# A change to a kernel

A Trainium2 kernel in raw Bass. Each change is traced through the code before it is run; then its result is given, and at the end why.

## The inputs

From the reference program:

~~~python
D_MODEL = 1024
BATCH = 1
SEQ = 256
DEPTH = 2
GRID_W = 64
CTX_LEN = 256
W_CONV = D_MODEL
W_LRU = D_MODEL
W_EVEN = W_CONV + W_LRU
N_LRU_HEADS = 8
LRU_HEAD_DIM = W_LRU // N_LRU_HEADS
CONV_WIDTH = 31
CONV_PAD = (15, 15)
SHORT_CONV_WIDTH = 4
SHORT_CONV_PAD = (2, 1)
LRU_C = 8.0
W_POOL = 2 * D_MODEL
POOL_WINDOWS = (2, 4, 8, 16)
N_POOL_GROUPS = len(POOL_WINDOWS)
POOL_GROUP_DIM = W_POOL // N_POOL_GROUPS
N_EVEN = (DEPTH + 1) // 2
N_ODD = DEPTH // 2
RMS_EPS = 1e-6
LN_EPS = 1e-5
DEPTH_2 = 1
A_HEADS = 4
A_DK = 128
A_DV = 128
A_KW = A_HEADS * A_DK
A_VW = A_HEADS * A_DV
A_CHUNK = 64
B_GROUPS = 4
B_GW = 128
B_W = B_GROUPS * B_GW
B_CHUNK = 2 * GRID_W
D_FF = -(-8 * D_MODEL // (3 * 256)) * 256
N_MOD = 6
EPS = 1e-6
CTX_STATE_COLS = 2 * A_KW + A_VW
IN_COLS = 3 * A_KW + 2 * A_VW + 2 * B_W + 2 * D_MODEL
_drawn_inputs = setup_inputs
def setup_inputs(seed=0):
    out = dict(first_inputs(seed))
    for name, value in second_inputs(seed + 1).items():
        if name != "x":
            out[name + "_2"] = value
    return out
def setup_inputs(seed=0):
    import zlib
    import numpy as np
    out = dict(_drawn_inputs(seed))
    spreads = {}
    factors = {'ev_conv_b': 8.0,
     'ev_ln_g': 5.793,
     'ev_ln_b': 21.59,
     'ev_b_r': 40.606,
     'ev_b_i': 21.451,
     'od_scale': 3.235,
     'ctx_2': 7.93,
     'c_ctx_2': 8.0,
     'b_mod_2': 5.358,
     'g_norm_a_2': 5.222,
     'ln_v_g_2': 8.0,
     'ln_v_b_2': 60.59,
     'b_s_2': 4.482}
    for name, (base, spread) in spreads.items():
        noise = np.random.default_rng([zlib.crc32(name.encode()), seed]).standard_normal(out[name].shape)
        drawn = base * np.exp(spread * noise) if base else spread * noise
        out[name] = __import__('jax').numpy.asarray(drawn.astype(out[name].dtype))
    for name, factor in factors.items():
        out[name] = (out[name] * factor).astype(out[name].dtype)
    return out
~~~

## The kernel

This version passes the check below. Parts that the changes do not touch are left out, as marked.

~~~python
from contextlib import ExitStack
import numpy as np
import concourse.bass as bass
from concourse import mybir
F32 = mybir.dt.float32
F32R = mybir.dt.float32r
I32 = mybir.dt.int32
ALU = mybir.AluOpType
ACT = mybir.ActivationFunctionType
P = 128
D = 1024
T = 256
KT = D // P
SLOTS = 4
# ... lines 15 to 20 left out
SCONV_TAPS = 4
SCONV_LEFT = 2
# ... lines 23 to 27 left out
FT = FF // P
PHASES = [
    ("xb", 2), ("vavg", 4), ("ga", 2), ("cv", 4), ("gb", 2), ("gates", 1), ("ya", 2), ("yb", 2),
    ("od_u", 4), ("od_g", 4), ("grp", 2), ("oda", 2), ("odb", 2),
    ("f", 2), ("i", 1), ("q", 1), ("uvo", 3), ("ga2", 2), ("gb2", 2), ("pab", 2), ("wo", 2), ("up", 11),
    ("dna", 2), ("dnb", 2), ("dnc", 2),
]
BASE, ROUNDS_OF = {}, {}
_n = 0
for _name, _rounds in PHASES:
# ... lines 38 to 44 stand in the diff
    ("norm_g", 16), ("mod_b", 48), ("ev_conv_w", 31 * 8), ("ev_conv_b", 8), ("ev_ln_g", 8), ("ev_ln_b", 8),
    ("ev_sconv_w", 32), ("ev_sconv_b", 8), ("ev_b_r", 16), ("ev_b_i", 16), ("ev_lam", 16), ("od_scale", 16),
    ("final_g", 8), ("b_mod_2", 48), ("g_mix_2", 8), ("g_ffn_2", 8), ("lb_gamma_2", 16), ("g_norm_a_2", 1),
# ... lines 48 to 55 left out
CONSTS = [("ident", P), ("ones", T), ("restart_f", T), ("restart_b", T), ("inv_count", len(WINDOWS) * GRID_W)]
CON = {}
# ... lines 58 to 62 left out
class Steps:
    def __init__(self, eng, sem):
        self.eng, self.sem, self.n = eng, sem, 0
    def do(self, ins):
        ins.then_inc(self.sem, 1)
        self.n = self.n + 1
        return self.n
    def sync(self, n=None):
        self.eng.wait_ge(self.sem, self.n if n is None else n)
# ... lines 72 to 77 left out
def build(nc, ins, out):
    with ExitStack() as ctx:
        base = nc.sbuf_base + (-nc.sbuf_base) % 32
        def at(name, kib, shape, dt=F32):
            return nc.alloc_sbuf_tensor_at(name, [P] + shape, dt, offset=base + int(kib * 1024))
        def sem(name):
            return ctx.enter_context(nc.semaphore(name))
        raw = [at(f"raw{j}", 4 * j, [8, P]) for j in range(SLOTS)]
        w_hi = [at(f"w_hi{j}", 16 + 4 * j, [8, P], F32R) for j in range(SLOTS)]
        w_lo = [at(f"w_lo{j}", 32 + 4 * j, [8, P], F32R) for j in range(SLOTS)]
        modw = [at(f"modw{j}", 48 + 4 * j, [D]) for j in range(MOD_SLOTS)]
        c_row = at("c_row", 64, [3, D])
# ... lines 90 to 92 left out
        mod = at("mod", 91, [MOD_TILES])
# ... lines 94 to 96 left out
        W = 94
        ident = con[:, CON["ident"]:CON["ident"] + P]
        ones = con[:, CON["ones"]:CON["ones"] + P]
        def col(name, n=0, k=1):
            return cols[:, COL[name] + n:COL[name] + n + k]
        used = [0]
        def columns(n):
# ... lines 104 to 110 stand in the diff
        u_lo = at("u_lo", W + 48, [KT, 2, T], F32R)
        XW = T + SCONV_TAPS
        xpad = at("xpad", W + 64, [KT, 2, XW])
# ... lines 114 to 154 left out
        sqc = at("sqc", W, [KT, T])
        sq2 = at("sq2", W + 48, [KT, T])
        t2 = at("t2", W + 56, [8, T])
        vr = at("vr", W + 64, [4, T])
        h2_hi = at("h2_hi", W + 68, [2, KT, T], F32R)
        h2_lo = at("h2_lo", W + 84, [2, KT, T], F32R)
        Lg = at("Lg", W, [2, HEADS, 2, T])
        Kk = at("Kk", W + 16, [2, HEADS, 2, T])
        V = at("V", W + 32, [HEADS, 2, T])
# ... lines 164 to 197 left out
        v4 = at("v4", W + 98, [2, T])
        sq5 = at("sq5", W, [KT, T])
# ... lines 200 to 206 stand in the diff
        ps_free = [sem(f"ps_free{j}") for j in range(SLOTS)]
        modw_in = [sem(f"modw_in{j}") for j in range(MOD_SLOTS)]
        modw_used = [sem(f"modw_used{j}") for j in range(MOD_SLOTS)]
        in_cc, in_con, in_x, in_ctx, in_crow = (sem(n) for n in ("in_cc", "in_con", "in_x", "in_ctx", "in_crow"))
# ... lines 211 to 218 left out
        crow_ready = sem("crow_ready")
        sq_ready = sem("sq_ready")
        stat_done = sem("stat_done")
# ... lines 222 to 227 stand in the diff
        lru_cols = sem("lru_cols")
        gates_pe = sem("gates_pe")
# ... lines 230 to 247 left out
        dve_step = sem("dve_step")
# ... lines 249 to 255 left out
        gate2, sc3, sh3, gate3 = columns(KT), columns(KT), columns(KT), columns(KT)
# ... lines 257 to 259 left out
        ccs = columns(2 * KT)
# ... lines 261 to 264 left out
        lb, oml, noml = (columns(2 * HEADS) for _ in range(3))
        block = ctx.enter_context(nc.Block())
        OPND, n = {}, 0
        for name, tiles in (("h0", 16), ("u", 8), ("cv", 4), ("ya", 8), ("yb", 8), ("h1", 8), ("d", 4), ("y", 8),
                            ("hc2", 8), ("h2", 8), ("oa", 1), ("ob", 1), ("m", 4), ("h3", 8), ("ff", FT)):
            OPND[name] = n
            n += tiles
        @block.sync
        def _(sp):
            sp.dma_start(ccs, ins["c_cols"]).then_inc(in_cc, 16)
            sp.dma_start(x[:], ins["xT"]).then_inc(in_x, 16)
# ... lines 276 to 283 stand in the diff
                sp.dma_start(c_row[:, n, :], ins["c_rows"][n:n + 1, :].partition_broadcast(P)).then_inc(in_crow, 16)
            def mod_group(g):
                for s in range(MOD_SLOTS):
                    if g:
                        sp.wait_ge(modw_used[s], g)
                    sp.dma_start(modw[s][:], ins["mod_w"][g * MOD_SLOTS + s]).then_inc(modw_in[s], 16)
            def rounds(first, end):
                with sp.Fori(first, end) as r:
# ... lines 292 to 333 stand in the diff
            sp.wait_ge(out_done, 16 * KT)
        @block.gpsimd
        def _(pool):
            with pool.Fori(0, ROUNDS) as r:
                for j in range(SLOTS):
                    pool.wait_ge(hi_ready[j], r + 1)
                    pool.tensor_tensor(w_lo[j][:], raw[j][:], w_hi[j][:].bitcast(F32),
# ... lines 341 to 353 stand in the diff
                    last = pe.matmul(bank[:, 0:width], ones, squares(k), start=(k == 0),
                                     stop=(k == tiles - 1))
                last.then_inc(stat_done, 1)
            def stream(name, hi, lo, width, opnds, tiles=KT, step=1, fill=None):
                def half(i, j, first=False):
                        pe.wait_ge(lo_ready[j], i + (BASE[name] + 1))
                        if not first:
                            pe.wait_ge(ps_free[j], i + BASE[name])
                        for k in range(tiles):
                            if j == 0 and opnds is not None:
                                pe.wait_ge(opnd, opnds + step * (k + 1))
                            pe.matmul(ps[j][:, 0:width], w_hi[j][:, k, :], hi(k), start=(k == 0), stop=False)
                            pe.matmul(ps[j][:, 0:width], w_hi[j][:, k, :], lo(k), start=False, stop=False)
                            last = pe.matmul(ps[j][:, 0:width], w_lo[j][:, k, :], hi(k), start=False,
                                             stop=(k == tiles - 1))
                        last.then_inc(pe_done[j], 1)
                peeled = 0
                if BASE[name] == 0:
                    peeled = 1
                    for j in range(SLOTS):
                        half(0, j, True)
                elif fill:
                    peeled = 1
                    fill(lambda j: half(0, j))
                with pe.Fori(peeled, ROUNDS_OF[name]) as i:
                    for j in range(SLOTS):
                        half(i, j)
            pe.wait_ge(in_con, 32)
# ... lines 382 to 388 stand in the diff
            stream("vavg", *own, T, None)
            stream("ga", *own, T, None)
            def taps(i, first=False, last_round=False):
                for j in range(SLOTS):
                    pe.wait_ge(lo_ready[j], i + (BASE["cv"] + 1))
                    if first:
                        pe.wait_ge(ps_free[j], BASE["cv"])
                        pe.wait_ge(opnd, OPND["cv"] + j + 1)
                    for k in range(8):
                        hi, lo = (a[:, j, bass.ds(i * 8 + k, T)] for a in (cv_hi, cv_lo))
                        pe.matmul(ps[j][:, 0:T], w_hi[j][:, k, :], hi, start=(first and k == 0), stop=False)
                        pe.matmul(ps[j][:, 0:T], w_hi[j][:, k, :], lo, start=False, stop=False)
                        last = pe.matmul(ps[j][:, 0:T], w_lo[j][:, k, :], hi, start=False,
                                         stop=(last_round and k == 7))
                    last.then_inc(pe_done[j], 1)
# ... lines 404 to 410 left out
            pe.wait_ge(opnd, OPND["u"] + KT)
            pe.wait_ge(var_ready, 3)
            def gates(j):
                pe.wait_ge(lo_ready[j], BASE["gates"] + 1)
                for e in range(2):
                    head = 2 * j + e
                    for b in range(4):
# ... lines 418 to 423 left out
                        last = pe.matmul(o, w_lo[j][:, k, :], u_hi[:, head, :, :], start=False, stop=True)
                        if e == 0 or b < 3:
                            last.then_inc(gates_pe, 1)
                    if e == 1:
                        last.then_inc(pe_done[j], 1)
# ... lines 429 to 440 left out
            def pair_stream(name, hi, lo, ready):
                with pe.Fori(0, ROUNDS_OF[name]) as i:
                    for j in range(SLOTS):
                        pe.wait_ge(lo_ready[j], i + (BASE[name] + 1))
                        pe.wait_ge(ps_free[j], i + BASE[name])
                        ready(i, j)
                        for e in range(2):
                            o = ps[j][:, e * T:(e + 1) * T]
                            for k in range(4):
                                pe.matmul(o, w_hi[j][:, 4 * e + k, :], hi(i, j, k), start=(k == 0), stop=False)
                                pe.matmul(o, w_hi[j][:, 4 * e + k, :], lo(i, j, k), start=False, stop=False)
                                last = pe.matmul(o, w_lo[j][:, 4 * e + k, :], hi(i, j, k), start=False, stop=(k == 3))
                        last.then_inc(pe_done[j], 1)
            pair_stream("grp", lambda i, j, k: d_hi[:, i * 8 + (4 * (j // 2) + k), :],
                        lambda i, j, k: d_lo[:, i * 8 + (4 * (j // 2) + k), :],
                        lambda i, j: pe.wait_ge(opnd, i * 2 + (OPND["d"] + 1 + j // 2)))
            stats(px[1], lambda k: sqc[:, k, :], 3 * KT)
# ... lines 458 to 468 stand in the diff
                    for h in range(HEADS):
                        if s == 0 and n == 0:
                            pe.wait_ge(ps_free[h], BASE["i"] + 1)
                        last = pe.transpose(px[2 * s + n][:, h * P:(h + 1) * P], V[:, h, s, n * P:(n + 1) * P], ident)
                    last.then_inc(hg_pe, 1)
            stream("q", *own2, T, None)
            stream("uvo", *own2, T, None)
            def direction(d):
                A, B, C = 4 + 4 * d, 9 * d, 0
                def keys(s):
                    for n in range(2):
                        pe.wait_ge(hg_act, 4 + 4 * d)
                        for h in range(2):
                            for tile in range(2):
                                last = pe.transpose(px[n][:, (2 * h + tile) * P:(2 * h + tile + 1) * P],
                                                    Kk[:, d, 2 * n + h, s, tile * P:(tile + 1) * P], ident)
                        last.then_inc(hg_pe, 1)
# ... lines 486 to 488 left out
                for h in range(HEADS):
                    for tile in range(2):
                        last = pe.matmul(px[0][:, h * P:(h + 1) * P], kdT[:, h, tile, :], vtok[:, 1, tile, h, :],
                                         start=(tile == 0), stop=(tile == 1))
                last.then_inc(hg_pe, 1)
# ... lines 494 to 497 left out
                for n, c in enumerate(order):
# ... lines 499 to 501 left out
                    for h in range(HEADS):
                        last = pe.matmul(px[n % 2][:, h * P:(h + 1) * P], kdT[rows, h, c // 2, :],
                                         vtok[rows, 0, c // 2, h, :], start=True, stop=True)
                    last.then_inc(hg_pe, 1)
                pe.wait_ge(hg_dve, B + 8)
                for h in range(HEADS):
                    for tile in range(2):
                        t = slice(tile * P, (tile + 1) * P)
                        r = 2 * (h % 2) + tile
                        last = pe.matmul(px[h // 2][:, r * P:(r + 1) * P], ki[:, h, t], qi[:, h, t], start=True,
                                         stop=True)
                last.then_inc(hg_pe, 1)
                pe.wait_ge(hg_dve, B + 9)
                for h in range(HEADS):
# ... lines 516 to 519 left out
                    for c in range(CHUNKS):
                        t = slice(c * CHUNK, (c + 1) * CHUNK)
                        o = px[2 + h // 2][:, (h % 2) * T + c * CHUNK:(h % 2) * T + (c + 1) * CHUNK]
                        last = pe.matmul(o, St[:, c, h, :], tq[:, h, t], start=False, stop=True,
                                         skip_group_check=True)
                last.then_inc(hg_pe, 1)
# ... lines 526 to 534 left out
            for n, src in ((0, v2), (1, vsq)):
                for g in range(HEADS):
                    last = pe.matmul(px[n][:, 0:T], ones, src[:, g, :], start=(g == 0), stop=(g == HEADS - 1))
                last.then_inc(sg_pe, 1)
            pe.wait_ge(sg_dve, 1)
            for c in range(2):
                for g in range(HEADS):
                    last = pe.transpose(px[c][:, g * P:(g + 1) * P], vn[:, g, c * P:(c + 1) * P], ident)
                last.then_inc(sg_pe, 1)
            pe.wait_ge(sg_act, 4)
            pe.wait_ge(in_sgu, 48)
            for g in range(HEADS):
                for c in range(2):
                    o = px[g // 2][:, (g % 2) * T + c * P:(g % 2) * T + (c + 1) * P]
                    pe.matmul(o, vt[:, c, g, :], wsT[:, g, :], start=True, stop=False)
                    last = pe.matmul(o, ones[0:1, :], bsr[0:1, g * P:(g + 1) * P], start=False, stop=True)
            last.then_inc(sg_pe, 1)
            def ab(part):
                return lambda i, j, k: ((oa_hi, oa_lo), (ob_hi, ob_lo))[j % 2][part][:, k, :]
            pair_stream("pab", ab(0), ab(1), lambda i, j: pe.wait_ge(opnd, OPND["oa"] + 1 + j % 2))
            pe.wait_ge(opnd, OPND["m"] + 4)
# ... lines 556 to 558 left out
            for name, k0, n in (("dna", 0, 8), ("dnb", 8, 8), ("dnc", 16, 6)):
                pe.wait_ge(opnd, OPND["ff"] + k0 + n)
# ... lines 561 to 563 left out
        def _(act):
            S = Steps(act, act_step)
            def hi(r, j):
                act.wait_ge(raw_in[j], (r + 1) * 16)
                act.activation(w_hi[j][:], raw[j][:], ACT.Copy).then_inc(hi_ready[j], 1)
            def phase(name, evac=None, last_round=False, first=0, end=None):
                n = (end or ROUNDS_OF[name]) - (1 if last_round else 0)
                if n > first:
                    with act.Fori(first, n) as i:
                        for j in range(SLOTS):
                            act.wait_ge(pe_done[j], i + (BASE[name] + 1))
# ... lines 575 to 577 left out
                if last_round:
                    for j in range(SLOTS):
                        act.wait_ge(pe_done[j], BASE[name] + n + 1)
# ... lines 581 to 583 left out
            act.activation(ccs, ccs, ACT.Silu).then_inc(cc_ready, 1)
# ... lines 585 to 591 left out
            act.wait_ge(softplus_in, 1)
            act.activation(lam_t[0], lam_t[0], ACT.Exp).then_inc(softplus_ex, 1)
# ... lines 594 to 601 stand in the diff
            for k in range(KT):
                for n, (src, w) in enumerate(((ctxT, 1), (sq0, 0))):
# ... lines 604 to 609 stand in the diff
                    act.activation(dst(k), src[:, k, :], ACT.Identity, bias=shift[:, k:k + 1]).then_inc(act_hi, 1)
            def xb(i, j):
                act.activation(xpad[:, i * SLOTS + j, :, SCONV_LEFT:SCONV_LEFT + T],
                               ps[j][:].rearrange("p (s t) -> p s t", s=2), ACT.Copy).then_inc(ps_free[j], 1)
            def vavg(dst, tile0):
                def evac(i, j):
                    tile = i * 2 + j // 2
                    if j % 2 == 0:
                        act.activation(dst[:, tile - tile0, CONV_LEFT:CONV_LEFT + T], ps[j][:, 0:T], ACT.Copy) \
                           .then_inc(ps_free[j], 1)
                    else:
                        act.activation(conv[:, tile, :], ps[j][:, 0:T], ACT.Sigmoid).then_inc(ps_free[j], 1)
                return evac
            def silu_to(dst):
                def evac(i, j):
                    act.activation(dst[:, i * SLOTS + j, :], ps[j][:, 0:T], ACT.Silu).then_inc(ps_free[j], 1)
# ... lines 626 to 629 left out
            act.wait_ge(opnd, OPND["u"] + KT)
            phase("ga", silu_to(ga))
            phase("cv", end=ROUNDS_OF["cv"] - 1)
            for j in range(SLOTS):
                act.wait_ge(pe_done[j], BASE["cv"] + ROUNDS_OF["cv"])
# ... lines 635 to 646 left out
            for k in range(KT):
                act.wait_ge(ln_norm, k + 1)
                act.activation(conv[:, k, :], conv[:, k, :], ACT.Silu, scale=col("ev_ln_g", k),
                               bias=col("ev_ln_b", k)).then_inc(ln_silu, 1)
            phase("gb", silu_to(gb), first=1)
            def sigmoids(p):
                if p >= LB // 2:
                    act.wait_ge(lru_free, 2 * p - LB + 2)
                for head in (2 * p, 2 * p + 1):
                    for g in range(4):
                        if head % 2 and g == 3:
                            act.wait_ge(pe_done[p], BASE["gates"] + 1)
# ... lines 659 to 661 left out
                        act.activation(dst[:, head % LB, d, :], px[g][:, :], ACT.Sigmoid,
                                       bias=col(name, KT * d + head)).then_inc(gates_out, 1)
# ... lines 664 to 684 left out
            def ya_next(j):
                act.wait_ge(pe_done[j], BASE["ya"] + 1)
# ... lines 687 to 703 left out
            def phase_sq(name, dst, last_round=False):
                n = ROUNDS_OF[name] - (1 if last_round else 0)
                with act.Fori(0, n) as i:
                    for j in range(SLOTS):
                        act.wait_ge(pe_done[j], i + (BASE[name] + 1))
# ... lines 709 to 725 left out
            act.activation(c_row[:, 2, :], c_row[:, 2, :], ACT.Silu).then_inc(crow_ready, 1)
            def od_u(i, j):
# ... lines 728 to 742 left out
            for k in range(KT):
                act.wait_ge(x3_ready, k + 1)
                act.activation(sqc[:, k, :], x[:, k, :], ACT.Square).then_inc(sq_ready, 1)
# ... lines 746 to 758 left out
            for n in range(4):
                act.wait_ge(hg_pe, n + 1)
                act.activation(vtok[:, n // 2, n % 2, :, :], px[n][:].rearrange("p (h e) -> p h e", h=HEADS),
                               ACT.Copy).then_inc(hg_act, 1)
# ... lines 763 to 786 left out
            def q_evac(i, j):
                act.activation(q[:, j, :], ps[j][:, 0:T], ACT.Copy).then_inc(ps_free[j], 1)
            phase("q", q_evac)
            exps(0)
            for n, (dst, func) in enumerate(((u2, ACT.Gelu_apprx_tanh), (v2, ACT.Gelu_apprx_tanh), (og2, ACT.Silu))):
                for j in range(SLOTS):
                    act.wait_ge(pe_done[j], BASE["uvo"] + n + 1)
                    act.activation(dst[:, j, :], ps[j][:, 0:T], func).then_inc(ps_free[j], 1)
                    hi(BASE["uvo"] + n + 1, j)
            def sigmoid_to(dst):
                def evac(i, j):
                    act.activation(dst[:, i * SLOTS + j, :], ps[j][:, 0:T], ACT.Sigmoid).then_inc(ps_free[j], 1)
# ... lines 799 to 825 left out
            def up(i, j):
                if j % 2 == 0:
                    act.wait_ge(ps_free[j + 1], i + BASE["up"])
                    act.activation(sa[:, j // 2, :], ps[j][:, 0:T], ACT.Silu).then_inc(ps_free[j], 1)
# ... lines 830 to 835 left out
        def _(v):
            S = Steps(v, dve_step)
            def tt_(o, a, b, op):
                return v.tensor_tensor(o, a, b, op)
            def modulate(count, src, rstd, scale, shift, tmp, hi, lo):
                for s in range(KT + 2):
# ... lines 842 to 844 left out
                    if s >= 2:
                        k = s - 2
                        v.wait_ge(act_hi, count + k + 1)
                        v.scalar_tensor_tensor(out=lo(k), in0=tmp[:, k, :], scalar=shift[:, k:k + 1],
                                               in1=hi(k).bitcast(F32), op0=ALU.add,
                                               op1=ALU.subtract).then_inc(opnd, 1)
            def mod_tiles(g, row):
                for s in range(MOD_SLOTS):
                    q = g * MOD_SLOTS + s
                    v.wait_ge(modw_in[s], 16 * (g + 1))
                    v.scalar_tensor_tensor(out=modw[s][:], in0=modw[s][:], scalar=1.0, in1=c_row[:, row, :],
# ... lines 856 to 863 stand in the diff
            S.sync()
            v.tensor_tensor(lam_t[0], lam, lam_t[1], ALU.min).then_inc(softplus_in, 1)
# ... lines 866 to 870 left out
            S.do(tt_(lam_t[0], lam_t[0], lam_t[2], ALU.mult))
            S.sync()
            S.do(tt_(lam_t[2], lam_t[0], lam_t[0], ALU.mult))
# ... lines 874 to 888 left out
            for n in range(2):
                v.wait_ge(stat_done, n + 1)
                v.tensor_scalar(t0[:, n, :], px[n][:, 0:T], 1.0 / D, EPS6, ALU.mult, ALU.add).then_inc(var_ready, 1)
# ... lines 892 to 900 left out
            v.wait_ge(mod0_done, 1)
# ... lines 902 to 914 left out
            for s in range(2 * KT + 1):
                if s < 2 * KT:
                    k, n = s // 2, s % 2
                    if s >= 4:
                        v.wait_ge(opnd, OPND["h0"] + s - 3)
                    S.do(v.tensor_scalar(t0[:, s % 4, :], (ctxT, sq0)[n][:, k, :], modA[1 - n][:, k:k + 1],
                                         modS[1 - n][:, k:k + 1], ALU.mult, ALU.add))
                if s:
                    k, n = (s - 1) // 2, (s - 1) % 2
                    S.sync(S.n - (1 if s < 2 * KT else 0))
                    v.wait_ge(h0_hi, s)
# ... lines 926 to 935 stand in the diff
                    v.wait_ge(ps_free[j], i + 1)
                    tmp = stmp[:, j]
                    def tap(n):
                        c0 = COL["ev_sconv_w"] + KT * n
                        return xpad[:, tile, :, n:n + T], cols[:, bass.ds(tile + c0, 1)]
                    src, w = tap(0)
                    S.do(v.tensor_scalar(tmp, src, w, cols[:, bass.ds(tile + COL["ev_sconv_b"], 1)], ALU.mult,
# ... lines 943 to 947 left out
                    src, w = tap(SCONV_LEFT)
                    S.sync()
                    S.do(v.scalar_tensor_tensor(out=src, in0=src, scalar=w, in1=tmp, op0=ALU.mult, op1=ALU.add))
                    S.sync()
# ... lines 952 to 957 stand in the diff
                    v.wait_ge(ps_free[2 * e], BASE["vavg"] + pair + 1)
                    v.wait_ge(ps_free[2 * e + 1], BASE["vavg"] + pair + 1)
                    mid = upad[:, tile, CONV_LEFT:CONV_LEFT + T]
                    S.do(tt_(mid, mid, conv[:, tile, :], ALU.mult))
                for n in range(CONV_TAPS):
                    for e, tile in enumerate(pair_tiles):
                        src = upad[:, tile, n:n + T]
                        w = col("ev_conv_w", KT * n + tile)
                        S.sync(S.n if n == CONV_TAPS - 1 and e else S.n - 1)
                        if n == 0:
                            S.do(v.tensor_scalar(conv[:, tile, :], src, w, col("ev_conv_b", tile), ALU.mult, ALU.add))
                            continue
                        a = v.scalar_tensor_tensor(out=conv[:, tile, :], in0=src, scalar=w, in1=conv[:, tile, :],
                                                   op0=ALU.mult, op1=ALU.add)
                        if n == CONV_TAPS - 1:
# ... lines 973 to 982 stand in the diff
                t = conv[:, CV + j, :]
                mid = slice(CONV_LEFT, CONV_LEFT + T)
                S.do(tt_(t, va_in[:, j, mid], t, ALU.mult))
                S.sync()
                S.do(v.memset(cv_lo[:, j, 0:CONV_LEFT].bitcast(F32), 0.0))
                S.do(v.memset(cv_lo[:, j, CONV_LEFT + T:UW].bitcast(F32), 0.0))
# ... lines 989 to 996 stand in the diff
            S.sync()
            S.do(tt_(lnt[:, 1, :], lnt[:, 0, :], lnt[:, 0, :], ALU.mult))
            v.wait_ge(stat_done, 4)
            S.do(v.tensor_scalar(lnt[:, 2, :], px[1][:, 0:T], 1.0 / D, EPS5, ALU.mult, ALU.add))
# ... lines 1001 to 1012 left out
            for k in range(KT):
# ... lines 1014 to 1019 left out
                v.tensor_tensor(ya_lo[:, k, :], conv[:, k, :], ya_hi[:, k, :].bitcast(F32), ALU.subtract) \
                 .then_inc(opnd, 1)
            def mods_used(g):
                for s in range(MOD_SLOTS):
                    v.wait_ge(modw_used[s], g)
            def affine_cols(scale, shift, g, b_name, b0, q0, src=mod):
                S.do(tt_(shift, src[:, q0:q0 + KT], col(b_name, b0, KT), ALU.add))
                S.do(tt_(scale, src[:, q0 + KT:q0 + 2 * KT], col(b_name, b0 + KT, KT), ALU.add))
                S.sync()
                S.do(v.scalar_tensor_tensor(out=scale, in0=scale, scalar=1.0, in1=g, op0=ALU.add, op1=ALU.mult))
# ... lines 1030 to 1049 left out
            def lru_scan(p):
# ... lines 1051 to 1075 left out
                for head in (2 * p, 2 * p + 1):
                    v.tensor_tensor(yb_lo[:, head, :], gb[:, head, :], yb_hi[:, head, :].bitcast(F32), ALU.subtract) \
                     .then_inc(opnd, 1)
            def add_half(name, gate, i, j):
                v.wait_ge(pe_done[j], i + (BASE[name] + 1))
# ... lines 1081 to 1108 left out
            for j in range(SLOTS):
                v.wait_ge(ps_free[j], BASE["od_u"])
# ... lines 1111 to 1115 left out
            v.wait_ge(opnd, OPND["h1"] + KT)
# ... lines 1117 to 1134 left out
            for g in range(len(WINDOWS)):
                for j in range(SLOTS):
                    v.wait_ge(ps_free[j], BASE["od_u"] + g + 1)
                if g:
                    v.wait_ge(opnd, OPND["d"] + g)
# ... lines 1140 to 1148 left out
                v.tensor_tensor(d_lo[:, 4 * g:4 * g + 4, :], pd[:], d_hi[:, 4 * g:4 * g + 4, :].bitcast(F32),
                                ALU.subtract).then_inc(opnd, 1)
                if g == 0:
                    v.wait_ge(crow_ready, 2)
                for s in range(MOD_SLOTS):
                    t = (8 + g) * MOD_SLOTS + s
                    v.wait_ge(modw_in[s], 16 * (9 + g))
# ... lines 1156 to 1159 left out
                    v.scalar_tensor_tensor(out=modw[s][:], in0=modw[s][:], scalar=1.0, in1=c_row[:, 1, :],
                                           op0=ALU.mult, op1=ALU.mult,
                                           accum_out=mod[:, t:t + 1]).then_inc(modw_used[s], 1)
            for i in S.loop(ROUNDS_OF["grp"], 2 * SLOTS):
                for j in range(SLOTS):
                    v.wait_ge(pe_done[j], i + (BASE["grp"] + 1))
                    v.wait_ge(ps_free[j], i + BASE["grp"])
# ... lines 1167 to 1178 left out
                    v.wait_ge(ps_free[j], i + (BASE["grp"] + 1))
                    S.do(v.tensor_copy(y_hi[:, bass.ds(t, 2), :], yt))
                    S.sync()
                    v.tensor_tensor(y_lo[:, bass.ds(t, 2), :], yt, y_hi[:, bass.ds(t, 2), :].bitcast(F32), ALU.subtract) \
                     .then_inc(opnd, 1)
# ... lines 1184 to 1191 stand in the diff
            modulate(KT, lambda k: ctx2T[:, k, :], vr[:, 3, :], sc2[1], sh2[1], t2, lambda k: h2_hi[:, 1, k, :], lambda k: h2_lo[:, 1, k, :])
            add_to_x("odb", gate1)
            rstd(7, px[0][:, 0:T], D, EPS6, vr[:, 1, :], vr[:, 0, :], 6)
            for k in range(KT):
                v.scalar_tensor_tensor(out=x[:, k, :], in0=x[:, k, :], scalar=col("final_g", k), in1=vr[:, 0, :],
                                       op0=ALU.mult, op1=ALU.mult).then_inc(x3_ready, 1)
# ... lines 1198 to 1209 stand in the diff
            S.sync()
            S.do(tt_(lb_t[0], g0, lb_t[2], ALU.subtract))
            v.tensor_tensor(lb_t[1], g1, lb_t[2], ALU.subtract).then_inc(lb_in, 1)
            v.wait_ge(lb_ex, 2)
            S.do(tt_(lb_t[1], lb_t[0], lb_t[1], ALU.add))
# ... lines 1215 to 1217 left out
            S.do(tt_(lb, lb_t[0], lb_t[1], ALU.mult))
            S.sync()
            S.do(v.tensor_scalar(oml, lb, -1.0, 1.0, ALU.mult, ALU.add))
# ... lines 1221 to 1226 stand in the diff
                    c = slice(HEADS * d + h, HEADS * d + h + 1)
                    S.do(v.tensor_scalar(Kk[:, d, h], Lg[:, d, h], noml[:, c], oml[:, c], ALU.mult, ALU.add))
                S.sync()
                for h in range(HEADS):
                    c = slice(HEADS * d + h, HEADS * d + h + 1)
                    a = v.tensor_scalar(Lg[:, d, h], Lg[:, d, h], oml[:, c], lb[:, c], ALU.mult, ALU.add)
                    if h == HEADS - 1:
# ... lines 1234 to 1239 stand in the diff
                starts = con[:, CON["restart_b" if d else "restart_f"]:][:, 0:T]
                all_on = con[:, CON["ones"]:CON["ones"] + T]
# ... lines 1242 to 1301 left out
            def split(hi, lo, src):
                S.do(v.tensor_copy(hi, src))
                S.sync()
                v.tensor_tensor(lo, src, hi.bitcast(F32), ALU.subtract).then_inc(opnd, 1)
# ... lines 1306 to 1354 left out
            for i in S.loop(ROUNDS_OF["pab"], 4):
                for e in range(2):
                    t = bass.ds(i * 4 + 2 * e, 2)
                    for part, gate in ((0, ga2), (1, gb2)):
                        j = 2 * e + part
                        v.wait_ge(pe_done[j], i + (BASE["pab"] + 1))
                        v.wait_ge(ps_free[j], i + BASE["pab"])
                        v.tensor_tensor(mt[:, e, part], ps[j][:].rearrange("p (n t) -> p n t", n=2), gate[:, t, :],
# ... lines 1363 to 1365 left out
                    S.do(tt_(mt[:, e, 0], mt[:, e, 0], mt[:, e, 1], ALU.add))
# ... lines 1367 to 1369 left out
                    v.tensor_tensor(m_lo[:, t, :], mt[:, e, 0], m_hi[:, t, :].bitcast(F32), ALU.subtract) \
                     .then_inc(opnd, 1)
# ... lines 1372 to 1377 stand in the diff
                    v.wait_ge(ps_free[2 * e], i + (BASE["up"] + 1))
                    v.wait_ge(pe_done[2 * e + 1], i + (BASE["up"] + 1))
                    v.wait_ge(ps_free[2 * e + 1], i + BASE["up"])
                    v.tensor_tensor(ff[:, e, :], ps[2 * e + 1][:, 0:T], sa[:, e, :], ALU.mult) \
                     .then_inc(ps_free[2 * e + 1], 1)
                    v.wait_ge(ps_free[2 * e + 1], i + (BASE["up"] + 1))
                    S.do(v.tensor_copy(ff_hi[:, t, :], ff[:, e, :]))
                    S.sync()
                    v.tensor_tensor(ff_lo[:, t, :], ff[:, e, :], ff_hi[:, t, :].bitcast(F32), ALU.subtract) \
                     .then_inc(opnd, 1)
# ... lines 1388 to 1393 left out
def halves(w, tiles, k0=0, n=8):
    w = w[k0 * P:(k0 + n) * P]
    b = w.reshape(n, P, w.shape[1] // P, P)[:, :, list(tiles), :].transpose(2, 1, 0, 3)
    if n < 8:
        b = np.concatenate([b, np.zeros((b.shape[0], P, 8 - n, P), b.dtype)], axis=2)
    return b
def pairs(w):
    return w.reshape(4, P, w.shape[1] // (2 * P), 2, P).transpose(2, 1, 3, 0, 4).reshape(-1, P, 8, P)
def weight_stream(a):
# ... lines 1403 to 1428 left out
    up = np.stack([halves(w, range(FT)), halves(w, range(FT, 2 * FT))], axis=1)
# ... lines 1430 to 1433 left out
def kernel(**inputs):
# ... lines 1435 to 1437 left out
    def feature_major(v):
        return np.ascontiguousarray(v.reshape(T, KT, P).transpose(2, 1, 0))
# ... lines 1440 to 1447 left out
            np.tile(1.0 / np.concatenate(count), (P, 1))]
    mod_w = np.concatenate([a["mod_w"][0][:, 2 * D:], a["mod_w"][1], a["w_mod_2"][0]], axis=1)
# ... lines 1450 to 1456 stand in the diff
        "cols": np.concatenate([a[n].reshape(-1, P) for n, _ in PARAMS]).T,
        "con": np.concatenate([r.astype(np.float32) for r in rows], axis=1),
# ... lines 1459 to 1461 left out
        "b_s": a["b_s_2"].reshape(1, HEADS * P),
        "stream": weight_stream(a),
# ... lines 1464 to 1466 left out
    ins = {n: nc.dram_tensor(f"in_{n}", v.shape, mybir.dt.from_np(v.dtype), kind="ExternalInput").ap()
# ... lines 1468 to 1473 left out
~~~

## The check

Each version is built for the chip and then run in the instruction-level simulator with its race detector on. The run must end, and the outputs must be finite and agree with the reference within bounds. A version can fail by a data race, a semaphore race, a deadlock, NaN or inf, wrong values, a read of memory that it has not written, or a refusal by the build. The simulator fills memory that was never written with NaN and refuses most reads of bytes that still belong to an earlier tile.

## Change 1, to the kernel above

~~~diff
--- before.py
+++ after.py
@@ -38,7 +38,6 @@
     BASE[_name], ROUNDS_OF[_name] = _n, _rounds
     _n += _rounds
 ROUNDS = _n
-MOD0_LOADS = 8
 MOD_TILES = KT + 3 * KT + 6 * KT
 MOD_SLOTS = 4
 PARAMS = [
@@ -104,7 +103,8 @@
             used[0] += n
             assert used[0] <= 448
             return small[:, used[0] - n:used[0]]
-        m0 = at("m0", W, [2 * KT, KT, P])
+        m0 = at("m0", W, [KT, 2 * D])
+        mrow = at("mrow", W + 64, [2 * D])
         h_hi = at("h_hi", W, [2, KT, T], F32R)
         h_lo = at("h_lo", W + 16, [2, KT, T], F32R)
         u_hi = at("u_hi", W + 32, [KT, 2, T], F32R)
@@ -200,7 +200,7 @@
         ps = [ctx.enter_context(nc.psum_tensor(f"ps{j}", [P, 2 * T], F32)) for j in range(SLOTS)]
         px = [ctx.enter_context(nc.psum_tensor(f"px{j}", [P, 2 * T], F32)) for j in range(4)]
         raw_in = [sem(f"raw_in{j}") for j in range(SLOTS)]
-        mod0_in = [sem(f"mod0_in{n}") for n in range(MOD0_LOADS)]
+        mod0_in = [sem(f"mod0_in{n}") for n in range(KT)]
         hi_ready = [sem(f"hi_ready{j}") for j in range(SLOTS)]
         lo_ready = [sem(f"lo_ready{j}") for j in range(SLOTS)]
         pe_done = [sem(f"pe_done{j}") for j in range(SLOTS)]
@@ -222,6 +222,8 @@
         var_ready = sem("var_ready")
         sd_ready = sem("sd_ready")
         opnd = sem("opnd")
+        mod0_rows = sem("mod0_rows")
+        mod0_out = sem("mod0_out")
         mod0_done = sem("mod0_done")
         softplus_in = sem("softplus_in")
         softplus_ex = sem("softplus_ex")
@@ -276,8 +278,8 @@
             sp.dma_start(ctxT[:], ins["ctxT"]).then_inc(in_ctx, 16)
             sp.dma_start(con[:], ins["con"]).then_inc(in_con, 16)
             sp.dma_start(cols[:], ins["cols"]).then_inc(in_con, 16)
-            for n in range(MOD0_LOADS):
-                sp.dma_start(m0[:, 2 * n:2 * n + 2], ins["mod0_w"][n]).then_inc(mod0_in[n], 16)
+            for k in range(KT):
+                sp.dma_start(m0[:, k, :], ins["mod0_w"][k]).then_inc(mod0_in[k], 16)
             for j in range(SLOTS):
                 sp.dma_start(raw[j][:], ins["stream"][j]).then_inc(raw_in[j], 16)
             for n in range(2):
@@ -292,42 +294,54 @@
                     for j in range(SLOTS):
                         sp.wait_ge(lo_ready[j], r)
                         sp.dma_start(raw[j][:], ins["stream"][r * SLOTS + j]).then_inc(raw_in[j], 16)
+            def round_and_mod(r, g):
+                for j in range(SLOTS):
+                    sp.wait_ge(lo_ready[j], r)
+                    sp.dma_start(raw[j][:], ins["stream"][r * SLOTS + j]).then_inc(raw_in[j], 16)
+                    sp.wait_ge(modw_used[j], g)
+                    sp.dma_start(modw[j][:], ins["mod_w"][g * MOD_SLOTS + j]).then_inc(modw_in[j], 16)
             mod_group(0)
-            rounds(1, 7)
-            mod_group(1)
-            rounds(7, 8)
-            mod_group(2)
-            rounds(8, 10)
-            mod_group(3)
+            rounds(1, 2)
+            round_and_mod(2, 1)
+            round_and_mod(3, 2)
+            rounds(4, 7)
+            round_and_mod(7, 3)
+            round_and_mod(8, 4)
+            round_and_mod(9, 5)
             rounds(10, 11)
-            mod_group(4)
-            mod_group(5)
-            rounds(11, 12)
-            mod_group(6)
-            mod_group(7)
-            rounds(12, BASE["od_u"])
+            round_and_mod(11, 6)
+            round_and_mod(12, 7)
+            rounds(13, BASE["od_u"])
             sp.wait_ge(opnd, OPND["yb"] + KT)
             sp.dma_start(c_row[:, 2, :], ins["c_rows"][2:3, :].partition_broadcast(P)).then_inc(in_crow2, 16)
             mod_group(8)
-            rounds(BASE["od_u"], BASE["od_u"] + 2)
-            for n in range(4):
-                if n < 3:
-                    rounds(BASE["od_u"] + 2 + 2 * n, BASE["od_u"] + 4 + 2 * n)
-                mod_group(9 + n)
+            rounds(BASE["od_u"], BASE["od_u"] + 4)
+            round_and_mod(BASE["od_u"] + 4, 9)
+            rounds(BASE["od_u"] + 5, BASE["od_u"] + 6)
+            round_and_mod(BASE["od_u"] + 6, 10)
+            rounds(BASE["od_u"] + 7, BASE["grp"])
+            round_and_mod(BASE["grp"], 11)
+            rounds(BASE["grp"] + 1, BASE["oda"])
             sp.wait_ge(opnd, OPND["d"] + 4)
             sp.dma_start(ctx2T[:], ins["ctx2T"]).then_inc(in_ctx2, 16)
-            rounds(BASE["grp"], BASE["oda"])
-            mod_group(13)
-            rounds(BASE["oda"], BASE["f"])
-            mod_group(14)
-            rounds(BASE["f"], BASE["i"])
-            for g in range(15, MOD_TILES // MOD_SLOTS):
+            rounds(BASE["oda"], BASE["odb"])
+            round_and_mod(BASE["odb"], 12)
+            rounds(BASE["odb"] + 1, BASE["i"])
+            for g in (13, 14, 15):
                 mod_group(g)
+            rounds(BASE["i"], BASE["q"])
+            mod_group(16)
+            mod_group(17)
             sp.wait_ge(ps_free[3], BASE["f"])
             sp.dma_start(wsT[:], ins["wsT"]).then_inc(in_sgu, 16)
             sp.dma_start(bsr[0:1, :], ins["b_s"]).then_inc(in_sgu, 16)
             sp.dma_start(tri[:], ins["tri"]).then_inc(in_sgu, 16)
-            rounds(BASE["i"], ROUNDS)
+            rounds(BASE["q"], BASE["up"])
+            sp.wait_ge(opnd, OPND["m"] + 4)
+            mod_group(18)
+            rounds(BASE["up"], BASE["up"] + 2)
+            mod_group(19)
+            rounds(BASE["up"] + 2, ROUNDS)
             for k in range(KT):
                 sp.wait_ge(stored, k + 1)
                 sp.dma_start(out[:, k, :], x[:, k, :]).then_inc(out_done, 16)
@@ -341,13 +355,18 @@
                                        ALU.subtract).then_inc(lo_ready[j], 1)
         @block.tensor
         def _(pe):
-            def mod0_part(first, end):
-                for n in range(first, end):
-                    pe.wait_ge(mod0_in[n // 2], 16)
-                    for k in range(KT):
-                        last = pe.matmul(px[3][:, 2 * n:2 * n + 2], m0[:, n, k, :], ccs[:, 2 * k:2 * k + 2],
+            def first_modulation():
+                for k in range(KT):
+                    pe.wait_ge(mod0_in[k], 16)
+                    for n in range(SLOTS):
+                        last = pe.matmul(ps[n][0:2, :], ccs[:, 2 * k:2 * k + 2], m0[:, k, n * 2 * T:(n + 1) * 2 * T],
                                          start=(k == 0), stop=(k == KT - 1))
-                return last
+                        if k == KT - 1:
+                            last.then_inc(mod0_rows, 1)
+                for n in range(2 * KT):
+                    pe.wait_ge(mod0_out, n // SLOTS + 1)
+                    last = pe.transpose(px[3][:, 2 * n:2 * n + 2], mrow[0:2, n * P:(n + 1) * P], ident[0:2, 0:2])
+                last.then_inc(mod0_done, 1)
             def stats(bank, squares, ready, signal=sq_ready, width=T, tiles=KT):
                 for k in range(tiles):
                     pe.wait_ge(signal, ready + k + 1)
@@ -382,7 +401,7 @@
             stats(px[0], lambda k: sq0[:, k, :], 0)
             stats(px[1], lambda k: sq0[:, k, :], KT)
             pe.wait_ge(cc_ready, 1)
-            mod0_part(0, 2 * KT).then_inc(mod0_done, 1)
+            first_modulation()
             both = (lambda k: h_hi[:, :, k, :], lambda k: h_lo[:, :, k, :])
             own = (lambda k: h_hi[:, 1, k, :], lambda k: h_lo[:, 1, k, :])
             stream("xb", *both, 2 * T, OPND["h0"], step=2)
@@ -458,11 +477,28 @@
             for name, k0 in (("oda", 0), ("odb", 8)):
                 pe.wait_ge(opnd, OPND["y"] + (4 if k0 == 0 else 8))
                 stream(name, lambda k: y_hi[:, k0 + k, :], lambda k: y_lo[:, k0 + k, :], T, None)
-            stats(px[0], lambda k: sq2[:, k, :], 4 * KT)
-            stats(px[2], lambda k: sqc[:, k, :], 5 * KT)
             both2 = (lambda k: h2_hi[:, :, k, :], lambda k: h2_lo[:, :, k, :])
             own2 = (lambda k: h2_hi[:, 0, k, :], lambda k: h2_lo[:, 0, k, :])
-            stream("f", *both2, 2 * T, OPND["h2"])
+            def context_first(_):
+                for s in (1, 0):
+                    for j in range(SLOTS):
+                        if s:
+                            pe.wait_ge(lo_ready[j], BASE["f"] + 1)
+                            pe.wait_ge(ps_free[j], BASE["f"])
+                        o = ps[j][:, s * T:(s + 1) * T]
+                        for k in range(KT):
+                            if j == 0:
+                                pe.wait_ge(opnd, OPND["hc2" if s else "h2"] + k + 1)
+                            pe.matmul(o, w_hi[j][:, k, :], h2_hi[:, s, k, :], start=(k == 0), stop=False)
+                            pe.matmul(o, w_hi[j][:, k, :], h2_lo[:, s, k, :], start=False, stop=False)
+                            last = pe.matmul(o, w_lo[j][:, k, :], h2_hi[:, s, k, :], start=False, stop=(k == KT - 1))
+                        if s == 0:
+                            last.then_inc(pe_done[j], 1)
+                        elif j == 0:
+                            stats(px[0], lambda k: sq2[:, k, :], 4 * KT)
+                        elif j == SLOTS - 1:
+                            stats(px[2], lambda k: sqc[:, k, :], 5 * KT)
+            stream("f", *both2, 2 * T, None, fill=context_first)
             stream("i", *both2, 2 * T, None)
             for s in range(2):
                 for n in range(2):
@@ -594,8 +630,9 @@
             for n in range(2):
                 act.wait_ge(var_ready, n + 1)
                 act.activation(t0[:, n, :], t0[:, n, :], ACT.Sqrt).then_inc(sd_ready, 1)
-            act.wait_ge(in_crow, 32)
-            act.activation(c_row[:, 0:2, :], c_row[:, 0:2, :], ACT.Silu).then_inc(crow_ready, 1)
+            for n in range(SLOTS):
+                act.wait_ge(mod0_rows, n + 1)
+                act.activation(mrow[0:2, n * 2 * T:(n + 1) * 2 * T], ps[n][0:2, :], ACT.Copy).then_inc(mod0_out, 1)
             for j in range(SLOTS):
                 hi(0, j)
             act.wait_ge(modc_ready, 1)
@@ -604,6 +641,8 @@
                     act.wait_ge(xn_ready, KT * n + k + 1)
                     act.activation(h_hi[:, n, k, :], src[:, k, :], ACT.Identity, scale=modA[w][:, k:k + 1],
                                    bias=modS[w][:, k:k + 1]).then_inc(h0_hi, 1)
+            act.wait_ge(in_crow, 32)
+            act.activation(c_row[:, 0:2, :], c_row[:, 0:2, :], ACT.Silu).then_inc(crow_ready, 1)
             def hi_tiles(count, dst, src, shift):
                 for k in range(KT):
                     act.wait_ge(pre_ready, count + k + 1)
@@ -856,8 +895,6 @@
                                            op0=ALU.mult, op1=ALU.mult,
                                            accum_out=mod[:, q:q + 1]).then_inc(modw_used[s], 1)
             v.wait_ge(in_con, 32)
-            S.do(v.memset(xpad[:, :, :, 0:SCONV_LEFT], 0.0))
-            S.do(v.memset(xpad[:, :, :, SCONV_LEFT + T:XW], 0.0))
             S.do(v.memset(warm, 1.0))
             lam = col("ev_lam", 0, 2 * KT)
             S.do(v.tensor_scalar(lam_t[1], lam, -1.0, None, ALU.mult))
@@ -926,10 +963,14 @@
                     v.tensor_tensor(h_lo[:, n, k, :], t0[:, (s - 1) % 4, :], h_hi[:, n, k, :].bitcast(F32),
                                     ALU.subtract).then_inc(opnd, 1)
             v.wait_ge(opnd, OPND["h0"] + 2 * KT)
+            S.do(v.memset(xpad[:, :, :, 0:SCONV_LEFT], 0.0))
+            S.do(v.memset(xpad[:, :, :, SCONV_LEFT + T:XW], 0.0))
             S.do(v.memset(upad[:, :, 0:CONV_LEFT], 0.0))
             S.do(v.memset(upad[:, :, CONV_LEFT + T:UW], 0.0))
             S.do(v.memset(cv_hi[:, :, 0:CONV_LEFT].bitcast(F32), 0.0))
             S.do(v.memset(cv_hi[:, :, CONV_LEFT + T:UW].bitcast(F32), 0.0))
+            S.sync()
+            v.wait_ge(crow_ready, 1)
             for i in S.loop(ROUNDS_OF["xb"], 5 * SLOTS):
                 for j in range(SLOTS):
                     tile = i * SLOTS + j
@@ -952,6 +993,10 @@
                     S.do(v.tensor_copy(u_hi[:, tile], src))
                     S.sync()
                     v.tensor_tensor(u_lo[:, tile], src, u_hi[:, tile].bitcast(F32), ALU.subtract).then_inc(opnd, 1)
+                    v.wait_ge(modw_in[j], i * 16 + 16)
+                    v.scalar_tensor_tensor(out=modw[j][:], in0=modw[j][:], scalar=1.0, in1=c_row[:, 0, :],
+                                           op0=ALU.mult, op1=ALU.mult,
+                                           accum_out=mod[:, bass.ds(tile, 1)]).then_inc(modw_used[j], 1)
             def convolve(pair):
                 pair_tiles = (2 * pair, 2 * pair + 1)
                 for e, tile in enumerate(pair_tiles):
@@ -973,10 +1018,8 @@
                             a.then_inc(conv_done, 1)
                         else:
                             S.do(a)
-            v.wait_ge(crow_ready, 1)
             convolve(0)
-            mod_tiles(0, 0)
-            mod_tiles(1, 0)
+            mod_tiles(2, 0)
             for j in range(CV):
                 for e in range(2):
                     v.wait_ge(ps_free[2 * (j % 2) + e], BASE["vavg"] + CV // 2 + j // 2 + 1)
@@ -989,8 +1032,10 @@
                 S.do(v.tensor_copy(cv_hi[:, j, mid], t))
                 S.sync()
                 v.tensor_tensor(cv_lo[:, j, mid], t, cv_hi[:, j, mid].bitcast(F32), ALU.subtract).then_inc(opnd, 1)
+            mod_tiles(3, 0)
+            mod_tiles(4, 0)
             convolve(1)
-            for g in range(2, 8):
+            for g in range(5, 8):
                 mod_tiles(g, 0)
             v.wait_ge(stat_done, 3)
             S.do(v.tensor_scalar(lnt[:, 0, :], px[0][:, 0:T], 1.0 / D, None, ALU.mult))
@@ -1184,8 +1229,6 @@
             mods_used(12)
             affine_cols(sc2[0], sh2[0], col("g_mix_2", 0, KT), "b_mod_2", 0, 4 * KT)
             affine_cols(sc2[1], sh2[1], col("g_mix_2", 0, KT), "b_mod_2", 0, 0, mod_c)
-            mod_tiles(12, 1)
-            mod_tiles(13, 1)
             rstd(6, px[1][:, 0:T], D, EPS, vr[:, 0, :], vr[:, 3, :], 5)
             add_to_x("oda", gate1)
             v.wait_ge(ps_free[3], BASE["oda"] + 2)
@@ -1198,12 +1241,6 @@
             v.wait_ge(x3_ready, KT)
             rstd(8, px[2][:, 0:T], D, EPS, vr[:, 2, :], vr[:, 1, :], 7)
             modulate(2 * KT, lambda k: x[:, k, :], vr[:, 1, :], sc2[0], sh2[0], t2, lambda k: h2_hi[:, 0, k, :], lambda k: h2_lo[:, 0, k, :])
-            for g in range(14, MOD_TILES // MOD_SLOTS):
-                mod_tiles(g, 1)
-            mods_used(MOD_TILES // MOD_SLOTS)
-            S.do(tt_(gate2, mod[:, 6 * KT:7 * KT], col("b_mod_2", 2 * KT, KT), ALU.add))
-            affine_cols(sc3, sh3, col("g_ffn_2", 0, KT), "b_mod_2", 3 * KT, 7 * KT)
-            S.do(tt_(gate3, mod[:, 9 * KT:10 * KT], col("b_mod_2", 5 * KT, KT), ALU.add))
             n = 2 * HEADS
             g0, g1 = col("lb_gamma_2", 0, n), col("lb_gamma_2", n, n)
             S.do(tt_(lb_t[2], g0, g1, ALU.max))
@@ -1221,6 +1258,8 @@
             S.sync()
             S.do(v.tensor_scalar(noml, oml, -1.0, None, ALU.mult))
             S.sync()
+            for g in range(12, 16):
+                mod_tiles(g, 1)
             for d in range(2):
                 for h in range(HEADS):
                     v.wait_ge(ps_free[h], BASE["f"] + d + 1)
@@ -1234,6 +1273,11 @@
                         a.then_inc(fk, 1)
                     else:
                         S.do(a)
+            for g in range(16, 18):
+                mod_tiles(g, 1)
+            mods_used(18)
+            S.do(tt_(gate2, mod[:, 6 * KT:7 * KT], col("b_mod_2", 2 * KT, KT), ALU.add))
+            affine_cols(sc3, sh3, col("g_ffn_2", 0, KT), "b_mod_2", 3 * KT, 7 * KT)
             def scans(d):
                 v.wait_ge(logf, d + 1)
                 along = slice(None) if d == 0 else slice(None, None, -1)
@@ -1372,6 +1416,10 @@
             add_to_x("wo", gate2)
             rstd(9, px[0][:, 0:T], D, EPS, v4[:, 0, :], v4[:, 1, :], 10)
             modulate(3 * KT, lambda k: x[:, k, :], v4[:, 1, :], sc3, sh3, t4, lambda k: h3_hi[:, k, :], lambda k: h3_lo[:, k, :])
+            mod_tiles(18, 1)
+            mod_tiles(19, 1)
+            mods_used(20)
+            S.do(tt_(gate3, mod[:, 9 * KT:10 * KT], col("b_mod_2", 5 * KT, KT), ALU.add))
             for i in S.loop(ROUNDS_OF["up"], 2):
                 for e in range(2):
                     t = i * 2 + e
@@ -1450,7 +1498,7 @@
     arrays = {
         "c_cols": np.stack([a["c"][0], a["c_ctx"]], axis=1).reshape(KT, P, 2).transpose(1, 0, 2).reshape(P, 2 * KT),
         "c_rows": np.stack([a["c"][0], a["c_2"][0], a["c_ctx_2"]]),
-        "mod0_w": halves(a["mod_w"][0], range(16)).reshape(MOD0_LOADS, 2, P, KT, P).transpose(0, 2, 1, 3, 4),
+        "mod0_w": a["mod_w"][0][:, :2 * D].reshape(KT, P, 2 * D),
         "mod_w": mod_w.T.reshape(MOD_TILES, P, D),
         "ctxT": feature_major(a["ctx"][0]),
         "xT": feature_major(a["x"][0]),
~~~

### Trace

1. The diff, in order.
 - `MOD0_LOADS` goes. `m0` becomes `[KT, 2 * D]`, and `mrow` is new at W+64. `mod0_in` has KT members; `mod0_rows` and `mod0_out` are new.
 - SP loads `m0` by k. `round_and_mod` interleaves `raw[j]` and `modw[j]`, and groups 1 to 19 move.
 - PE: `first_modulation` uses `ps[0..3]`, `mrow` and `px[3]`. `context_first` splits the first round of "f" and moves two `stats`.
 - ACT: copies into `mrow`; the `c_row` Silu moves later.
 - DVE: `xpad` memsets move; groups 0 and 1 enter the "xb" loop; groups 2 to 19 and gate2, sc3, gate3 move.
 - Host: `mod0_w` is sliced and reshaped.

2. Is the new arithmetic the same? `m0[:, k, c]` holds row k*128+p, column c, and `ccs[:, 2*k:2*k+2]` holds the same k rows. `ps[n][0:2, :]` is [2, 512], one 2 KiB bank, K=128, M=2. Tile n of `mrow` transposes from [2, 128] to [128, 2] with `ident[0:2, 0:2]`, landing in `px[3][:, 2*n:2*n+2]`, the old layout. All operands are F32, and `in_con` 32 was awaited before. The shapes close.

3. Do the banks collide? Four groups are open at once, in four different banks. At k=7 bank 0 ends and ACT reads `ps[0]` while PE writes `ps[1]`. The "xb" peel skips `ps_free`: can it overwrite `ps[3]` under ACT's copy? The transpose of n=12 waits `mod0_out` 4, so every copy is complete before "xb" starts. That line closes it.

4. Space: `m0` is 8*2048*4 = 64 KiB, W to W+64, as before. `mrow` takes 8 KiB at W+64, inside `xpad` (8*2*260*4 = 16640 bytes). The old code zeroed `xpad` padding early, in rows 1040 bytes apart, and that padding had to survive until "xb"; so no other tensor of any size could be live there early. The memsets now follow `OPND["h0"] + 2 * KT`, which follows `mod0_done`, hence all reads of `mrow`. The added `S.sync()` orders them before the taps. ACT's "xb" writes use columns 2 to 257 and follow `pe_done`. No overlap stays unordered.

5. Early cycle: ACT waits `mod0_rows` after `var_ready`; PE reaches `first_modulation` after `stats`, which feed `var_ready`. ACT then copies, PE transposes, and DVE gets `mod0_done`. There is no loop in the waits. `crow_ready` 1 comes after ACT's sixteen h_hi writes, and DVE awaits it after finishing h0. Fine.

6. Groups 0 and 1: bases are xb 0, vavg 2, ga 6, cv 8, gb 12, od_u 19, od_g 23, grp 27, oda 29, odb 31, f 33, i 35, q 36, up 48. Trip i=0 awaits `modw_in[j]` 16, writes tile j and makes `modw_used[j]` 1. SP at round 2 needs `lo_ready[j]` 2 (round 1 split, after xb round 0), then used 1, and sends group 1. Trip i=1 awaits 32 and writes tiles 4 to 7. The new instruction is not an `S.do`, so `5 * SLOTS` is untouched. `mod[:, bass.ds(tile, 1)]` is an output at a run-time offset, as `u_hi[:, tile]` is. One load per slot is in flight at a time.

7. Groups 2 to 7. Group 2 goes with round 3 (used 2, lo_ready 3). `convolve(0)` needs round 2. The CV loop needs rounds 4 and 5, which SP sends before blocking at group 3. Group 3 at round 7 needs used 3, from `mod_tiles(2, 0)`. Groups 4 and 5 at rounds 8 and 9 need lo_ready 8 and 9, split while "ga" is evacuated, plus `mod_tiles` 3 and 4. Group 7 at round 12 needs lo_ready 12, after PE's cv round 10, whose operands DVE finished in the CV loop. No cycle.

8. Groups 8 to 11: DVE trip g=1 issues its `d` operand, then needs group 9, which now follows `raw[j]` of round 23. That needs lo_ready 23, after od_u round 21. Could ACT's evacuation there wait on DVE? Its lines are left out, but everything DVE gives for g=1 is incremented before the block. Group 10 at round 25 and group 11 at round 27 have the same form. `ctx2T` now follows round 28, which needs only lo_ready 28, split from round 27.

9. `context_first`: PE needs lo_ready[j] 34, ps_free 33 and `hc2`. DVE issues `hc2` before `add_to_x("odb", gate1)`, and odb streams before. `stats(px[0], ...)` now follows the j=0 context part, so ACT must split round 33 slot 0 before it needs anything that those stats feed. ACT's odb lines are left out; the split belongs to the evacuation of round 32, ahead of the x3 squares that are printed after it. SP has sent round 33, since it blocks only at group 13, after round 34.

10. Bits: in `ps[j]` the s=1 group stops before s=0 starts. The Trainium skill's PSUM page says a `first_mm` clears bits over the bank, not data, so columns T to 2T keep their sums. The halves match `both2`, with s=0 first. `pe_done[j]` rises once per slot, and `Fori(1, 2)` does round 34.

11. Groups 12 to 17. SP sends group 12 with round 31 after used 12. Groups 13 to 15 need `mod_tiles` 12 to 14, which follow DVE's `lb_ex` wait. Round 35 comes after them: if ACT did the lb exponentials after "f", splitting round 35 would cycle. Those ACT lines are left out, so this stays open; DVE's Kk needs lb first, so an earlier place is natural. Groups 16 and 17 follow round 35, and DVE's f loop needs rounds 33 and 34. `gate2` reads tiles 48 to 55, sc3 and sh3 tiles 56 to 71, and group 17 ends at 71; `mods_used(18)` covers it.

12. Groups 18 and 19: `gate3` reads tiles 72 to 79. Group 18 waits `OPND["m"] + 4`. Round 49 needs lo_ready 49, split after wo, free of DVE's group 19 wait. Group 19 needs used 19 from `mod_tiles(18, 1)`. The first `S.sync()` in "up" covers the added `S.do`. Would a later tensor lie over `modw` (48 to 64 KiB) or `c_row` (64 to 76)? Printed late buffers start at W=94; the remaining allocations are left out.

13. Weighing: no printed line yields a fault. The riskiest new access is `mrow` over `xpad` with `ps` reused unguarded by `ps_free`, closed by `pe.wait_ge(mod0_out, n // SLOTS + 1)` and `v.wait_ge(mod0_done, 1)`. The residual risk is a slot deadlock around ACT lines left out, or an overlay on `modw`. The forecast is a pass.

Verdict before the run: it passes the check (chance of passing: 77 in 100).

### Result

The version passed the check.

## Why change 1 passed

A near version failed with a data race:

~~~text
RaceCondition: Single-core race (core 0)
READ(xpad_79) without proper synchronization with prior op WRITE(xpad_79) which is DVE instruction #85, but this READ is only synchronized with DVE instructions through #84.
Prior Instruction I-7101 : DVE Memset wait:S[opnd]>=16 out=[dt.float32@xpad_79_set:[[4160, 128], [260, 16], [1, 2]]] mode=Const constant=0  update:S[dve_step]++1
[cut]
~~~

From that version to this one (the hunks that bear on the fault; 4 others are left out):

~~~diff
--- before.py
+++ after.py
@@ -966,4 +970,5 @@
             S.do(v.memset(cv_hi[:, :, 0:CONV_LEFT].bitcast(F32), 0.0))
             S.do(v.memset(cv_hi[:, :, CONV_LEFT + T:UW].bitcast(F32), 0.0))
+            S.sync()
             v.wait_ge(crow_ready, 1)
             for i in S.loop(ROUNDS_OF["xb"], 5 * SLOTS):
~~~

The weakest place is the moved `xpad` memsets. `mrow` now occupies bytes of `xpad`, so the padding can be zeroed only once `mrow` has been read; the change does it after `v.wait_ge(opnd, OPND["h0"] + 2 * KT)`, shortly before the "xb" loop. There `tap(0)` reads `xpad[:, tile, :, n:n + T]` with n = 0, padding columns 0 and 1 included. In the kernel before the change the memsets stood after `v.wait_ge(in_con, 32)`, and the printed `S.sync()` before the `ALU.min` instruction covered them.

The new `S.sync()` before `v.wait_ge(crow_ready, 1)` takes over. It waits for every counted memset, so both `xpad` writes are complete before the first tap. The near version lacks that line. Its message names DVE #85, a Memset that carries `S[opnd]>=16`, which fits the first instruction after the `opnd` wait: the left padding. The reader is not named; likely it is the first `tap(0)` `tensor_scalar`, ordered only through #84.

The rule comes from the message and from the code's `Steps`: program order on DVE alone does not order a read after an earlier write. The Trainium skill's VectorE page agrees that the DRAIN after each op does not make a same-engine read after write safe, and it reports that AWS's compiler treats one as needing a semaphore. The regrouped loads and moved `mod_tiles` do not explain this message.

The trace in hindsight. The forecast was right. Step 4 decided it: "The added `S.sync()` orders them before the taps" is exactly what the near version lacked. Step 13 ranked `mrow` and the unguarded `ps` as riskiest instead; those closures hold, but the near run broke at the padding.

Recounted, step 1 overstates the moves: on SP group 8 keeps its place, and on DVE groups 5 to 11 keep theirs. Step 4's view that nothing else lives early in `xpad` was inferred from the old memsets. Step 8's od_u evacuation, step 9's odb evacuation, step 11's lb exponentials and step 12's overlay on `modw` rested on left-out lines. The passing run settles them for the simulator: no cycle and no reported conflict there. A chip run of either version is not run.

To carry over. To move a memset from early setup to just before a loop that reads its bytes on the same VectorE queue, find between the last memset and the first read a semaphore wait that covers the memsets, or an explicit drain; the wait on `crow_ready` here does not, and the syncs that covered them at the old place no longer do.
